# A change to a kernel

A Trainium2 kernel in raw Bass. Each change is traced through the code before it is run; then its result is given, and at the end why.

## The inputs

From the reference program:

~~~python
D_MODEL = 2048
BATCH = 1
SEQ = 256
DEPTH = 2
CTX_LEN = 256
GRID_W = 64
N_EVEN = (DEPTH + 1) // 2
N_ODD = DEPTH // 2
ADA_CHUNKS = 6
NORM_EPS = 1e-6
A_WIDTH = D_MODEL // 2
A_HEAD_DIM = 64
A_HEADS = A_WIDTH // (2 * A_HEAD_DIM)
ROPE_BASE = 10000.0
Q_BLOCK = 128
B_WIDTH = D_MODEL - A_WIDTH
B_HEAD_DIM = 64
B_HEADS = B_WIDTH // B_HEAD_DIM
DECAY_LORA = 64
ICLR_LORA = 64
GATE_LORA = 160
GN_EPS = 64e-5
B_COLS = 3 * B_WIDTH + 2 * DECAY_LORA + 2 * ICLR_LORA + GATE_LORA
IN_COLS = 3 * A_WIDTH + B_COLS
CONV_WIDTH = 31
CONV_CH = D_MODEL
D_FF = 4 * D_MODEL
kernel_name = 'hybrid_diffattn_rwkv7_conformer_dit'
~~~

The reference program's inputs, by name, type and shape:

~~~text
x: float32 [1, 256, 2048]
c: float32 [1, 2048]
ctx: float32 [1, 256, 2048]
c_ctx: float32 [2048]
ada_w: float32 [2, 2048, 12288]
ada_b: float32 [2, 12288]
norm1_g: float32 [2, 2048]
norm2_g: float32 [2, 2048]
mlp_w1: float32 [2, 2048, 8192]
mlp_w2: float32 [2, 8192, 2048]
mix_in_w: float32 [1, 2048, 6560]
mix_out_w: float32 [1, 2048, 2048]
q_norm_g: float32 [1, 64]
k_norm_g: float32 [1, 64]
lambda_q1: float32 [1, 64]
lambda_k1: float32 [1, 64]
lambda_q2: float32 [1, 64]
lambda_k2: float32 [1, 64]
subln_g: float32 [1, 128]
shift_mu: float32 [1, 3488]
decay_w0: float32 [1, 2, 1024]
decay_up: float32 [1, 2, 64, 1024]
iclr_a0: float32 [1, 2, 1024]
iclr_up: float32 [1, 2, 64, 1024]
gate_up: float32 [1, 160, 1024]
k_k: float32 [1, 1024]
k_a: float32 [1, 1024]
r_k: float32 [1, 16, 64]
gn_w: float32 [1, 1024]
gn_b: float32 [1, 1024]
conv_pw1_w: float32 [1, 2048, 4096]
conv_pw1_b: float32 [1, 4096]
conv_dw_w: float32 [1, 31, 2048]
conv_dw_b: float32 [1, 2048]
conv_ln_g: float32 [1, 2048]
conv_ln_b: float32 [1, 2048]
conv_pw2_w: float32 [1, 2048, 2048]
conv_pw2_b: float32 [1, 2048]
~~~

## The kernel

This version passes the check below. Parts that the changes do not touch are left out, as marked.

~~~python
from contextlib import ExitStack
import itertools
import numpy as np
import concourse.bass as bass
from concourse import mybir
ALU = mybir.AluOpType
ACT = mybir.ActivationFunctionType
F32 = mybir.dt.float32
F32R = mybir.dt.float32r
AX_X = mybir.AxisListType.X
P = 128
D = 2048
# ... lines 13 to 16 left out
NB = 512
# ... lines 18 to 20 left out
HEADS = 8
HD = 64
# ... lines 23 to 68 left out
        t = t.reshape(2, P, HD).transpose(1, 0, 2)
        t = np.repeat(t[:, :, None], 2, 2).reshape(P, 2 * 2 * HD)
        return np.concatenate([t, t], 1)
    c["cos"], c["sin"] = lay(cos), lay(sin)
    return {k: np.ascontiguousarray(v, np.float32) for k, v in c.items()}
class Steps:
    def __init__(self, eng, sem):
        self.eng, self.sem, self.base, self.n = eng, sem, 0, 0
    def inc(self, ins):
        ins.then_inc(self.sem, 1)
        self.n += 1
    def wait(self):
        self.eng.wait_ge(self.sem, self.base + self.n)
    def link(self, ins):
        self.inc(ins)
        self.wait()
    def enter(self, i, per):
        self.start, self.per = self.base + self.n, per
        self.base, self.n = i * per + self.start, 0
    def leave(self, trips):
        assert self.n == self.per, ("steps per iteration", self.n)
        self.base, self.n = self.start + trips * self.per, 0
def rows_of(v):
    return v.rearrange("(j p) -> j p", p=P)
P0 = dict(n1g0=0, n1g1=16, n2g0=32, n2g1=48, dwb=64, lng=80, lnb=96)
P0_ROWS = 112
P1 = dict(pw1b=0, mu=32, a0=60, kk=76, ka=84, rk=92, gnw=100, gnb=108)
P1_ROWS = 116
(C_MR, C_MK, C_MV, C_A0, C_A1, C_KK, C_KA, C_RK, C_GW, C_GB) = range(10)
C_HR, C_OR, C_OKA = 10, 13, 16
C_N = 17
# ... lines 100 to 110 stand in the diff
    def __init__(self, reg, off):
        self.reg, self.off = reg, off
    def n(self, per, c=0):
        return self.reg * per + (self.off * per + c)
    def ds(self, n, first=0):
        return bass.ds(self.reg * n + (self.off * n + first), n)
    def next(self):
        return Pass(self.reg, self.off + 1)
    def last(self):
        return Pass(self.reg, self.off - 1)
def rwkv_memory(nc):
    t = {}
    with ExitStack() as s:
        def sb(name, *shape, dt=F32):
            t[name] = s.enter_context(nc.sbuf_tensor("rw_" + name, list(shape), dt))
        sb("smask", P, 2, 4 * P)
        sb("lmask", P, LEVELS, 2, HB)
        sb("tri", P, 2, P + 1)
        sb("blk", P, P)
        sb("table", P, HEADS, C_N)
        sb("cur", P, C_N)
        sb("gn", P, 2)
        sb("bv", P, SEQ)
        sb("rkv", P, 3, 2, SEQ + 2)
        sb("wup", P, 2, P)
        sb("aup", P, P)
        sb("gup", P, 2, P)
        sb("al", P, TOK)
        sb("th", P, 2, TOK)
        sb("sg", P, 2, SEQ)
        sb("r", P, SEQ)
# ... lines 142 to 190 left out
def build_trunk(nc, a, out):
    with ExitStack() as top:
# ... lines 193 to 239 left out
            with ExitStack() as t:
                diag = sb(t, "diag", [P, DIAG_SLOTS, PE_F, P])
            xa = sb(s, "xa", [P, KT, 2, SEQ], F32R)
            xa_hi, xa_lo = xa[:, :, 0, :], xa[:, :, 1, :]
            rdiag = sb(s, "rdiag", [P, 2, P])
            with ExitStack() as t:
                hT_hi = sb(t, "hT_hi", [P, KT, SEQ], F32R)
                hT_lo = sb(t, "hT_lo", [P, KT, SEQ], F32R)
                late = sb(t, "late", [P, NB])
            lpiece = [line[:, 2, :], line[:, 3, :], late[:, :]]
            lacc, lrow = line[:, 0:2, :], rdiag[:, 0, :]
            with ExitStack() as t:
                gpad = sb(t, "gpad", [P, KT, SEQ + 2 * PADW])
                cu = sb(t, "cu", [P, KT, SEQ])
        rw, at = rwkv_memory(nc)
        stage = hbuf[:, 0, :].rearrange("p (b n) -> p b n", n=NB)
        turn = hbuf[:, 1, 0:2 * NB].rearrange("p (s n) -> p s n", n=NB)
        table = lambda n: hbuf[:, 1, 2 * NB + n * P:2 * NB + (n + 1) * P].rearrange("p (t d) -> p t d", d=HD)
        cos_k, sin_k, cos_q, sin_q = table(0), table(1), table(2), table(3)
        gain_k, gain_q = table(4)[:, 0, :], table(4)[:, 1, :]
        head_k = hbuf[:, 1, 0:4 * P].rearrange("p (t n) -> p t n", n=P)
        head_q = hbuf[:, 1, 4 * P:6 * P].rearrange("p (t n) -> p t n", n=P)
        lq = hbuf[:, 1, 2 * NB + 5 * P:2 * NB + 7 * P].rearrange("p (i d) -> p i d", d=HD)
        turn_ss, turn_std = hbuf[:, 1, 4 * NB - P:4 * NB - P + 16], hbuf[:, 1, 4 * NB - P + 16:4 * NB - P + 32]
        sub, lam = hbuf[:, 1, 4 * NB - P + 32:4 * NB - P + 33], hbuf[:, 1, 4 * NB - P + 40:4 * NB - P + 48]
        raw_in = [sem(f"raw_in{c}") for c in range(NCH)]
        hi_done, lo_done = sem("hi_done"), sem("lo_done")
        pe_chunk = sem("pe_chunk")
        pe_ada = sem("pe_ada")
        ada_part = sem("ada_part")
        ada_st = sem("ada_st")
# ... lines 271 to 277 stand in the diff
        COLS = P0_ROWS + P1_ROWS + 2 * 96
        cst_in, cv_in, rows_in, x_in = sem("cst_in"), sem("cv_in"), sem("rows_in"), sem("x_in")
        init_done, sig_done, s_ready = sem("init_done"), sem("sig_done"), sem("s_ready")
        pt_ps, pt_ok = sem("pt_ps"), sem("pt_ok")
        xt_ok = sem("xt_ok")
        ADA_ORDER = [0, 4, 1, 5, 2, 6, 3, 7]
        mt_ps, cols_ok = sem("mt_ps"), sem("cols_ok")
        norm_std, norm_xn, tr_ps, tr_ts, tr_hi, tr_lo = (sem(n) for n in ("norm_std", "norm_xn", "tr_ps", "tr_ts", "tr_hi", "tr_lo"))
        norm_sq, norm_sum = sem("norm_sq"), sem("norm_sum")
        mix_ev_a, mix_ev_d = sem("mix_ev_a"), sem("mix_ev_d")
        mix_st = [sem(f"mix_st{b}") for b in range(4)]
        dve_s, act_s = sem("dve_steps"), sem("act_steps")
        bar = sem("stage_end")
        gate_in = sem("gate_in")
        out_done = sem("out_done")
        pool_go = sem("pool_go")
        w = {"in": a["mix_in_w"][0], "out": a["mix_out_w"][0], "pw1": a["conv_pw1_w"][0], "pw2": a["conv_pw2_w"][0]}
        def ada_src(layer, col):
            return a["ada_w"][layer].rearrange("(p k) n -> p k n", k=KT)[:, :, bass.ds(col, NB)]
        def weight_src(mat, col, n=NB, row=0):
            return mat[bass.ds(row, D), bass.ds(col, n)].rearrange("(k p) n -> p k n", p=P)
        def send(sp, src, n, before, between=None):
            for c in range(NCH):
                if before is not None:
                    kind, i = before
                    if kind == "product":
                        sp.wait_ge(hi_done, i * 4 + (c + 1))
                        sp.wait_ge(lo_done, i * 4 + (c + 1))
                    else:
                        sp.wait_ge(pe_ada, i * 4 + (c + 1))
                sp.dma_start(raw[:, c, :, 0:n], src[:, c * CHUNK:(c + 1) * CHUNK, :]).then_inc(raw_in[c], 16)
                if between:
                    between(c)
        def send_ada(sp, layer, col, before):
            send(sp, ada_src(layer, col), NB, before)
# ... lines 313 to 328 left out
        def act_ada(act, layer, col, q, slot, stored, acc):
            act.wait_ge(pe_ada, q * 4 + 4)
            act.wait_ge(ada_st, stored)
            nc.scalar.activation(part[:, slot, :], ps[:, ADA_ACC[acc], :], ACT.Copy).then_inc(ada_part, 1)
            act.wait_ge(ada_part, q + 1)
            act.dma_start(mod_d[layer, :, bass.ds(col, NB)], part[0:P:32, slot, :]).then_inc(ada_st, 16)
# ... lines 335 to 444 left out
        def act_first_split(act, c):
            act.wait_ge(raw_in[c], ADA_A * 16 + 16)
# ... lines 447 to 503 left out
                n = n0 + i
                act.wait_ge(tr_ts, n + 1)
                nc.scalar.activation(hi(i), tmpa[:, n % 2, :].rearrange("p (a t) -> p a t", a=per), ACT.Copy).then_inc(tr_hi, 1)
        def act_stats(act, q, x, xn, tiles):
            for t in range(tiles):
                ins = nc.scalar.activation(xn[:, t, :], x[:, t, :], ACT.Square, accum_out=small[:, t:t + 1])
            ins.then_inc(norm_sq, 1)
            act.wait_ge(norm_sq, q + 1)
            nc.scalar.activation(small[:, 4:4 + tiles], small[:, 0:tiles], ACT.Sqrt, scale=1.0 / D,
                                 bias=epsc[:, 0:1]).then_inc(norm_std, 1)
        def dve_scale(dve, q, steps, x, xn, tiles):
            dve.wait_ge(norm_std, q + 1)
            steps.link(nc.vector.reciprocal(small[:, 8:8 + tiles], small[:, 4:4 + tiles]))
            for t in range(tiles):
                ins = nc.vector.tensor_scalar(xn[:, t, :], x[:, t, :], small[:, 8 + t:9 + t], None, ALU.mult)
            ins.then_inc(norm_xn, 1)
        def mod_columns(pe, n):
            for m in range(n):
                mm = pe.matmul(ps[:, 6, 32 * m:32 * m + 32], mrow[:, m, :], sel[:, :], start=True, stop=True)
            mm.then_inc(mt_ps, 1)
        def parts_of(layer, chunk):
            return 4 if (layer, chunk) in PARTED else 1
        def load_mod_rows(pool, m, layer, chunk):
            for o in range(2):
                for g in range(parts_of(layer, chunk + o)):
                    r0, col = 32 * g + 16 * o, (chunk + o) * D
                    pool.dma_start(mrow[r0:r0 + 16, m, :], rows_of(mod_d[layer, g, col:col + D])).then_inc(rows_in, 16)
        GATES = [(0, 2), (0, 5), (1, 2), (1, 5)]
        GATE_END = [sum(16 + 16 * parts_of(*x) for x in GATES[:n + 1]) for n in range(4)] + [0]
        def gate_bias(pool, l, c):
            pool.dma_start(gate[:, :], a["ada_b"][l:l + 1, c * D:(c + 1) * D].to_broadcast([P, D])).then_inc(gate_in, 16)
# ... lines 535 to 541 stand in the diff
            eng.wait_ge(bar, 4 * n)
        def mix_bank(m, lane):
            return lane + 4 * (m % 2)
        def mix_out(m):
            if m < 6:
                tts = [2, 3] if m < 2 else [0, 1, 2, 3]
                banks = [0, 2] if m < 2 else [0, 1, 2, 3]
                return [(b, qkv_d[t * P:(t + 1) * P, m * NB:(m + 1) * NB], P, 0) for b, t in zip(banks, tts)]
            res = []
            for j in range(4):
                r0 = (m - 6) * NB + j * P
                rows = min(P, B_COLS - r0)
                t0 = SEQ if m < 8 or r0 >= GL0 else 0
                res.append((j, rwkv_d[r0:r0 + rows, t0:TOK], rows, t0))
            return res
        def mix_groups(m):
            g = []
            for b, dst, rows, t0 in mix_out(m):
                if m < 6:
                    t = (2 + b // 2) if m < 2 else b
                    g.append((False, (0, NB), lambda k, t=t: mx_hi[:, k, t * P:(t + 1) * P],
                              lambda k, t=t: mx_lo[:, k, t * P:(t + 1) * P], ps[:, mix_bank(m, b), :], True))
                else:
                    g.append((True, (b * P, (b + 1) * P), lambda k, t0=t0: mx_hi[:, k, t0:TOK],
                              lambda k, t0=t0: mx_lo[:, k, t0:TOK], ps[:, mix_bank(m, b), 0:TOK - t0], True))
            return g
        def evacuated(m, bank):
# ... lines 569 to 582 stand in the diff
                M_STEPS.append(min(M_STEPS[-1] + STEP_RATE[m], ADA_M * KT))
        M_SUM = {}
        for b in range(ADA_M):
            t = next(j for j in range(len(M_STEPS)) if M_STEPS[j] >= (b + 1) * KT) + 1
            while t % NCH not in (1, 2) or t in M_SUM:
                t += 1
            M_SUM[t] = b
        M_INSIDE = M_SUM
        def load_piece(sp, n):
            b, k = divmod(n, KT)
            layer, col = mix_ada(b)
            if n >= M_BUF:
                sp.wait_ge(macc_ok, n - M_BUF + 1)
            sp.dma_start(piece[n % M_BUF], ada_src(layer, col)[:, k, :]).then_inc(piece_in[n % M_BUF], 16)
        def piece_step(dve, n):
            b, k = divmod(n, KT)
            acc, scale = macc[b % 3], s32[:, k, 0:1]
            dve.wait_ge(piece_in[n % M_BUF], 16 * (n // M_BUF + 1))
            if k == 0:
                if b >= 3:
                    dve.wait_ge(mrow_ps, b - 2)
                nc.vector.tensor_scalar(acc, piece[n % M_BUF], scale, None, ALU.mult).then_inc(macc_ok, 1)
            else:
                dve.wait_ge(macc_ok, n)
                nc.vector.scalar_tensor_tensor(out=acc, in0=piece[n % M_BUF], scalar=scale, in1=acc,
                                               op0=ALU.mult, op1=ALU.add).then_inc(macc_ok, 1)
        def sum_rows(pe, m, c, b):
            pe.wait_ge(macc_ok, (b + 1) * KT)
            if m >= 1:
                pe.wait_ge(mix_ev_a, evacuated(m - 1, c - 1))
            pe_partition_sums(pe, mix_bank(m + 1, c - 1), macc[b % 3]).then_inc(mrow_ps, 1)
        def keep_rows(act, m, c, b):
            layer, col = mix_ada(b)
            act.wait_ge(mrow_ps, b + 1)
            act.wait_ge(mrow_st, 16 * b)
            nc.scalar.activation(mline, ps[:, mix_bank(m + 1, c - 1), 0:P], ACT.Copy).then_inc(mrow_ok, 1)
            act.wait_ge(mrow_ok, b + 1)
            store_rows(act, layer, col, mline).then_inc(mrow_st, 16)
# ... lines 621 to 732 left out
            return x.rearrange("p d (o t) -> p d o t", o=1).to_broadcast([P, x.shape[1], n, x.shape[2]])
        def scores_of(c):
            return rw["scl"][:, c - 2, :, :] if LAT[c] else rw["scc"][:, c, :, :]
        def bt(c, inst):
            return scores_of(c)[:, inst, 2 * P:3 * P] if LAT[c] else scores_of(c)[:, inst, P:2 * P]
        flat = lambda n: rw[n][:, :, :, :].rearrange("p d c s -> p (d c s)")
        lora_in = flat("ep").rearrange("p (j s t) -> p j s t", j=2, s=2)
        gate_rows = flat("en")[:, 0:2 * (SEQ + 2)].rearrange("p (s t) -> p s t", s=2)
        def rwkv_pool(pool, first):
            R = rw["rkv"]
            def load_inputs(x):
                pool.wait_ge(rws["v"], x.n(1, 1))
                pool.wait_ge(rws["z_ps"], x.n(2, 2))
                pool.wait_ge(rws["a_ps"], x.n(2, 2))
                pool.sem_inc(pool_go, 1)
                for j, r0 in ((1, AW), (2, 2 * AW)):
                    pool.dma_start(R[:, j, :, 1:SEQ + 1], rwkv_d[x.ds(P, r0), :].rearrange("p (s t) -> p s t", s=2)).then_inc(rws["in"], 16)
                pool.dma_start(R[:, 0, 1, 1:SEQ + 1], rwkv_d[x.ds(P), SEQ:TOK]).then_inc(rws["in"], 16)
                pool.dma_start(rw["wup"][0:HD, :, :], a["decay_up"][0].rearrange("d r n -> r d n")[:, :, x.ds(P)]).then_inc(rws["in"], 16)
                pool.dma_start(rw["aup"][:, :], a["iclr_up"][0].rearrange("d r n -> (d r) n")[:, x.ds(P)]).then_inc(rws["in"], 16)
                pool.dma_start(rw["wup"][HD:HD + 1, :, :], a["decay_w0"][:, :, x.ds(P)]).then_inc(rws["in"], 16)
            def load_gate_up(x):
                pool.wait_ge(rws["g_ps"], x.n(1, 1))
                pool.sem_inc(pool_go, 1)
                pool.dma_start(rw["gup"][:, 0, :], a["gate_up"][0, 0:P, x.ds(P)]).then_inc(rws["gin"], 16)
                pool.dma_start(rw["gup"][0:32, 1, :], a["gate_up"][0, P:GATE, x.ds(P)]).then_inc(rws["gin"], 16)
            if first:
                load_inputs(Pass(0, 0))
                return
            stage_end(pool, 2)
            with pool.Fori(0, HEADS - 1) as i:
# ... lines 764 to 770 stand in the diff
            for j, r0 in enumerate((WL0, AL0)):
                act.dma_start(lora_in[:, j, :, 1:SEQ + 1], rwkv_d[r0:r0 + P, :].rearrange("p (s t) -> p s t", s=2)).then_inc(rws["lora"], 16)
            act.dma_start(gate_rows[:, 0, 1:SEQ + 1], rwkv_d[GL0:GL0 + P, SEQ:TOK]).then_inc(rws["lora"], 16)
            act.dma_start(gate_rows[0:32, 1, 1:SEQ + 1], rwkv_d[GL0 + P:GL0 + GATE, SEQ:TOK]).then_inc(rws["lora"], 16)
        def act_lora_squash(act):
            W = rws
            act.wait_ge(W["init"], 1)
            nc.scalar.activation(rw["th"][:, 0, :], rw["t12"][:, 0, :], ACT.Tanh).then_inc(W["cst2"], 1)
            act.wait_ge(W["cst2"], 1)
            act.dma_start(rw["th"][0:HD, 1, :], rw["th"][HD:P, 0, :]).then_inc(W["th"], 16)
            act.wait_ge(W["init"], 2)
            nc.scalar.activation(rw["sg"][:, 0, :], rw["t12"][:, 1, 0:SEQ], ACT.Sigmoid).then_inc(W["cst2"], 1)
            nc.scalar.activation(rw["sg"][0:32, 1, :], rw["t12"][0:32, 1, SEQ:TOK], ACT.Sigmoid).then_inc(W["cst2"], 1)
        def act_constant_loads(act):
            for n in ("tri", "blk", "smask", "lmask"):
                t = rw[n]
                dst = t[:, :] if n == "blk" else (t[:, :, :, :] if n == "lmask" else t[:, :, :])
                src = a[n]
                if n == "smask" or n == "tri":
                    src = src.rearrange("p (d n) -> p d n", d=2)
                if n == "lmask":
                    src = src.rearrange("p (l d n) -> p l d n", l=LEVELS, d=2)
                act.dma_start(dst, src).then_inc(rws["cst"], 16)
        def rwkv_act(act, steps, attention):
            W = rws
            four = lambda b: ps[:, b, :].rearrange("p (t s) -> p t s", t=4)
            def rates(x):
                act.wait_ge(W["k"], x.n(1, 1))
                nc.scalar.activation(rw["t12"][:, 0, :], rw["k"][:, :], ACT.Square, scale=rw["cur"][:, C_KK:C_KK + 1]).then_inc(W["sq"], 1)
                for d in range(2):
                    act.wait_ge(W["a_ps"], x.n(2, d + 3))
                    nc.scalar.activation(rw["a"][:, d, :], ps[:, prep_bank(x, d), :], ACT.Sigmoid,
# ... lines 803 to 1242 left out
        def rwkv_pe(pe, attention):
            W = rws
            R = rw
            half = lambda h: slice(h * HD, (h + 1) * HD)
            def rates(x, bank_free):
                pe.wait_ge(W["in"], x.n(96, 96))
                bank_free()
                for d in range(2):
                    pe.matmul(ps[:, prep_bank(x, d), :], R["aup"][half(d), :], R["al"][half(d), :], start=True, stop=True).then_inc(W["a_ps"], 1)
# ... lines 1252 to 1284 left out
            def scores(x, c, first):
# ... lines 1286 to 1290 left out
                for inst in range(4):
# ... lines 1292 to 1296 left out
                    rhs = R["kx"][half(h), d, t, :, :] if LAT[c] else R["kx"][half(h), d, t, 0, :]
                    pe.matmul(ps[:, b, 0:w_], R["bh"][half(h), d, t, :], rhs, start=True, stop=True)
                    pe.matmul(ps[:, b, w_:2 * w_], R["kh"][half(h), d, t, :], rhs, start=True, stop=True).then_inc(W["sc_ps"], 1)
# ... lines 1300 to 1313 left out
            def corners(x, h):
                free_of_scores(x, NTB[h])
                for c in range(4):
                    for d in range(2):
                        t = SCAN[d][c]
                        mm = pe.matmul(ps[late_half(d), NTB[h], c * HB:(c + 1) * HB], R["kx"][half(h), d, t, 0, late_half(d)],
                                       R["bh"][half(h), d, t, own_half(d)], start=(c == 0), stop=True, skip_group_check=True)
# ... lines 1321 to 1417 left out
            def inputs_of(x, c):
                for inst in range(4):
                    d, h = inst // 2, inst % 2
                    mm = pe.matmul(ps[:, RHB[h], d * HD:(d + 1) * HD], bt(c, inst), R["vt"][:, SCAN[d][c], half(h)],
                                   start=(d == 0), stop=(c == 0), skip_group_check=True)
                return mm
            def outputs_of(c):
                for part in range(3):
                    for inst in range(4):
                        d, h = inst // 2, inst % 2
                        t, o = SCAN[d][c], ps[half(h), 2, d * P:(d + 1) * P]
                        l, r = ((R["vt"][:, t, half(h)], R["scl"][:, c - 2, inst, 3 * P:4 * P]),
                                (R["sp"][half(h), (c - 1) % 2, d, :], R["kx"][half(h), d, t, 1, :]),
# ... lines 1431 to 1433 left out
            def scan(x, last):
# ... lines 1435 to 1437 left out
                for c in range(4):
                    if c:
                        pe.wait_ge(W["sp"], x.n(3, c))
                        for inst in range(4):
                            d, h = inst // 2, inst % 2
                            mm = pe.matmul(ps[:, RHB[h], d * HD:(d + 1) * HD], R["kx"][half(h), d, SCAN[d][c], 0, :], R["sp"][half(h), (c - 1) % 2, d, :],
# ... lines 1444 to 1470 left out
                    if c < 3:
                        for inst in range(4):
                            d, h = inst // 2, inst % 2
                            t, o = SCAN[d][c], ps[half(h), 3, d * HD:(d + 1) * HD]
                            pe.matmul(o, R["kht"][:, d, t, half(h)], R["vt"][:, t, half(h)], start=True, stop=False)
                            mm = pe.matmul(o, R["bht"][:, d, t, half(h)], R["u"][:, inst, :], start=False, stop=True)
# ... lines 1477 to 1527 left out
        B_OFF = Q_ALL
# ... lines 1529 to 1540 left out
        MROW_LOADS = sum(parts_of(l, c + o) for l, c in ((0, 3), (1, 0)) for o in range(2))
# ... lines 1542 to 1563 left out
        def late_step(dve, n):
# ... lines 1565 to 1567 left out
            if k == 0:
                if b >= 2:
                    dve.wait_ge(mrow_ps, ADA_M + b - 1)
# ... lines 1571 to 1575 left out
        def late_sum(pe, m, b):
# ... lines 1577 to 1583 left out
            else:
                pe.wait_ge(res_ps, 4 * i + 5)
            if b:
                pe.wait_ge(mrow_ok, ADA_M + b)
            pe_partition_sums(pe, L_BANK[k], lacc[:, b % 2, :]).then_inc(mrow_ps, 1)
        def late_rows(act, m, b):
            act.wait_ge(mrow_ps, ADA_M + b + 1)
            if b:
                act.wait_ge(mrow_st, 16 * (ADA_M + b))
            nc.scalar.activation(lrow, ps[:, L_BANK[m % 8], 0:P], ACT.Copy).then_inc(mrow_ok, 1)
            act.wait_ge(mrow_ok, ADA_M + b + 1)
            store_rows(act, 1, 2 * D + b * NB, lrow).then_inc(mrow_st, 16)
        def sync_rest(sp):
            src = lambda m: ("product", m - 1)
            for e in range(4):
                send(sp, weight_src(w["out"], e * NB), NB, src(M_OUT + e) if e else ("ada", Q_ALL - 1))
            def mlp(l, m0):
                for i in range(Q4):
                    for k in range(8):
                        m = 8 * i + k
                        s_w = weight_src(a["mlp_w1"][l], i * D + k * NB) if k < 4 else weight_src(a["mlp_w2"][l], (k - 4) * NB, NB, i * D)
                        send(sp, s_w, NB, src(m0 + m))
            mlp(0, M_MLP0)
            for n in range(8):
                send(sp, weight_src(w["pw1"], n // 2 * NB + n % 2 * D), NB, src(M_PW1 + n))
            for n in range(4):
                send(sp, weight_src(w["pw2"], n * NB), NB, src(M_PW2 + n))
            mlp(1, M_MLP1)
            for k in range(4):
                sp.wait_ge(res_add, 36 + k + 1)
                sp.dma_start(out[0, :, k * NB:(k + 1) * NB].rearrange("(t p) n -> p t n", p=P), hbuf[:, :, k * NB:(k + 1) * NB]).then_inc(out_done, 16)
# ... lines 1615 to 1621 stand in the diff
            pool.dma_start(hbuf[:, :, :], a["x"][0].rearrange("(t p) d -> p t d", p=P)).then_inc(rest_in, 16)
            pool.wait_ge(mrow_zero, 1)
            load_mod_rows(pool, 0, 0, 3)
            load_mod_rows(pool, 1, 1, 0)
            for j, (n, (l, c)) in enumerate(((4, (0, 5)), (20, (1, 2)), (24, (1, 5)))):
                pool.wait_ge(res_add, n)
                if n == 4:
                    pool.wait_ge(mt_ps, 1)
                    for b in range(L_BUF):
                        load_late(pool, b)
                if n == 20:
                    pool.wait_ge(mrow_st, 16 * (ADA_M + ADA_L))
                gate_bias(pool, l, c)
                for g in range(parts_of(l, c)):
                    gate_part(pool, j + 1, l, c, g)
                if n == 4:
                    for b in range(L_BUF, ADA_L * KT):
                        load_late(pool, b)
                if n == 20:
                    for k in range(4):
                        pool.dma_start(line[0:1, k, :], a["conv_pw2_b"][:, k * NB:(k + 1) * NB]).then_inc(rest_in, 16)
                    pool.wait_ge(tr_ps, TR1 + 8)
                    for o in range(2):
                        pool.dma_start(rdiag[16 * o:16 * o + 16, 0, :], rows_of(mod_d[1, 0, (3 + o) * D:(4 + o) * D])).then_inc(rows_in, 16)
        def act_rest(act, steps):
            stage_end(act, 3)
            def rows_high(c):
                if c < 4:
                    nc.scalar.activation(xa_hi[:, 4 * c:4 * c + 4, :], yT[:, 4 * c:4 * c + 4, :], ACT.Copy).then_inc(ysp_hi, 1)
            rows_high(0)
            act_split(act, M_OUT, M_OUT + B_OFF, NB, lambda c: rows_high(c + 1))
# ... lines 1653 to 1723 left out
        def dve_rest(dve, steps):
# ... lines 1725 to 1756 left out
            def norm(q, tr0, o, m):
                if q == 2:
                    dve.wait_ge(mrow_st, 16 * (ADA_M + ADA_L))
# ... lines 1760 to 1879 left out
        def pe_rest(pe):
# ... lines 1881 to 1903 left out
            def mlp(m0, abase, rbase, tr0):
                for i in range(Q4):
                    for k in range(8):
                        r = 8 * i + k
                        def rows_kept(r=r):
                            if m0 == M_MLP0 and sum(1 for x in L_SUM if x < r):
                                pe.wait_ge(mrow_ok, ADA_M + sum(1 for x in L_SUM if x < r))
# ... lines 1911 to 1935 left out
            pe.wait_ge(mrow_ok, ADA_M + ADA_L)
# ... lines 1937 to 1982 left out
                if n == 1:
                    pe.wait_ge(rows_in, 16 * 19 + 16 * (MROW_LOADS + 2))
                    pe.matmul(ps[:, 6, 0:32], rdiag[0:32, 0, :], sel[0:32, :], start=True, stop=True).then_inc(mt_ps, 1)
            norm(3, TR2)
            mlp(M_MLP1, 16, 24, TR2)
        block = top.enter_context(nc.Block())
        @block.sync
        def _(sp):
            sp.dma_start(cvec[:, 0, :], a["c"].rearrange("a (p k) -> p (a k)", k=KT)).then_inc(cv_in, 16)
            sp.dma_start(cvec[:, 1, :], a["c_ctx"].rearrange("(p k) -> p k", k=KT)).then_inc(cv_in, 16)
            sp.dma_start(ident[:, :], a["ident"]).then_inc(cst_in, 16)
            sp.dma_start(sel[:, :], a["sel"]).then_inc(cst_in, 16)
            sp.dma_start(x4[:, 0:2, :], a["ctx"][0].rearrange("(t p) d -> p t d", p=P)).then_inc(x_in, 16)
            sp.dma_start(x4[:, 2:4, :], a["x"][0].rearrange("(t p) d -> p t d", p=P)).then_inc(x_in, 16)
            for q in range(ADA_A):
                send_ada(sp, 0, ADA_ORDER[q] * NB, ("ada", q - 1) if q else None)
            for m in range(MIX_M):
                n = min(NB, IN_COLS - m * NB)
                def pieces(c, m=m):
                    if m == 1 and c == 0:
                        sp.wait_ge(tr_lo, 16)
                        sp.wait_ge(col_ps, ADA_A)
                        sp.wait_ge(pt_ok, 1)
                        for k in range(M_BUF):
                            load_piece(sp, k)
                    elif m > 1:
                        t = 4 * (m - 2) + c
                        for k in range(M_STEPS[t] + M_BUF, min(M_STEPS[t + 1] + M_BUF, ADA_M * KT)):
                            load_piece(sp, k)
                send(sp, weight_src(w["in"], m * NB, n), n, ("product", m - 1) if m else ("ada", ADA_A - 1), pieces)
            for k in range(M_STEPS[4 * (MIX_M - 2)] + M_BUF, ADA_M * KT):
# ... lines 2014 to 2022 stand in the diff
            pool.wait_ge(init_done, 1)
            rows = [(0, "n1g0", a["norm1_g"][0]), (0, "n1g1", a["norm1_g"][1]), (0, "n2g0", a["norm2_g"][0]),
                    (0, "n2g1", a["norm2_g"][1]), (0, "dwb", a["conv_dw_b"][0]), (0, "lng", a["conv_ln_g"][0]),
                    (0, "lnb", a["conv_ln_b"][0]), (1, "pw1b", a["conv_pw1_b"][0]),
                    (1, "mu", a["shift_mu"][0, 0:27 * P]), (1, "a0", a["iclr_a0"][0].rearrange("d n -> (d n)")),
                    (1, "kk", a["k_k"][0]), (1, "ka", a["k_a"][0]), (1, "rk", a["r_k"][0].rearrange("h n -> (h n)")),
                    (1, "gnw", a["gn_w"][0]), (1, "gnb", a["gn_b"][0])]
            for t, name, v in rows:
                r0 = (P0 if t == 0 else P1)[name]
                pool.dma_start(prow[t][r0:r0 + v.shape[0] // P, :], rows_of(v)).then_inc(rows_in, 16)
            pool.dma_start(prow[1][P1["mu"] + 27:P1["mu"] + 28, 0:32], a["shift_mu"][0:1, 27 * P:B_COLS]).then_inc(rows_in, 16)
            pool.dma_start(dwr, a["conv_dw_w"][0]).then_inc(rows_in, 16)
            for l in range(2):
                pool.dma_start(brow[l][0:96, :], rows_of(a["ada_b"][l])).then_inc(rows_in, 16)
            for src, dst in ((a["cos"], cos_k), (a["sin"], sin_k)):
                pool.dma_start(dst, src.rearrange("p (a n) -> p a n", a=4)[:, 0:2, 0:HD]).then_inc(at_cst, 16)
            pool.dma_start(gain_k, a["k_norm_g"].to_broadcast([P, HD])).then_inc(at_cst, 16)
            pool.dma_start(gain_q, a["q_norm_g"].to_broadcast([P, HD])).then_inc(at_cst, 16)
            for i, n in enumerate(("lambda_q1", "lambda_k1", "lambda_q2", "lambda_k2")):
                pool.dma_start(lq[:, i, :], a[n].to_broadcast([P, HD])).then_inc(at_cst, 16)
            pool.dma_start(sub, a["subln_g"].rearrange("a p -> p a")).then_inc(at_cst, 16)
            for n, (m, banks) in enumerate(TURNS):
                pool.wait_ge(at_rp, n + 1)
                for b, dst, rows, t0 in mix_out(m):
                    if b in banks:
                        pool.dma_start(dst, stage[:, b, :]).then_inc(turn_st, 16)
            pool.wait_ge(turn_st, 32 * len(TURNS))
            pool.wait_ge(at_rp, 7)
            pool.dma_start(head_k, qkv_d[:, AW:AW + P].rearrange("(t p) n -> p t n", p=P)).then_inc(at_head_in, 16)
            pool.dma_start(head_q, qkv_d[SEQ:TOK, 0:P].rearrange("(t p) n -> p t n", p=P)).then_inc(at_head_in, 16)
            for b in range(4):
# ... lines 2054 to 2066 left out
        def _(act):
# ... lines 2068 to 2073 left out
            for q in range(ADA_A):
# ... lines 2075 to 2097 left out
            for m in range(MIX_M):
                if m + 1 < MIX_M:
                    act_split(act, m + 1, ADA_A + m + 1, min(NB, IN_COLS - (m + 1) * NB), lambda c, m=m: rows_at(m, c))
# ... lines 2101 to 2136 left out
            def squares(i):
                act.wait_ge(at_o, i + 1)
                for t in range(2):
                    steps.inc(nc.scalar.activation(A["junk"][:, t, :], ps[:, 5, t * P:(t + 1) * P], ACT.Square,
                                                   accum_out=A["st"][:, 40 + t:41 + t]))
            def root(i):
                steps.wait()
                if i:
                    act.wait_ge(at_on, i)
                nc.scalar.activation(A["st"][:, 46:48], A["st"][:, 40:42], ACT.Sqrt, scale=1.0 / P, bias=epsc[:, 0:1]).then_inc(at_std2, 1)
                act.wait_ge(at_std2, i + 1)
            def attention(first_rates, first_decays, first_exponentials):
                keys(0)
                for n in range(HEADS + 1):
                    if n < HEADS:
                        exponentials(n, (0, 1, 2))
                    if n:
                        first_turned(n - 1)
                    if n == HEADS:
                        first_decays()
                    if n < HEADS:
                        exponentials(n, (3,))
                    if n:
                        squares(n - 1)
                    if n + 1 < HEADS:
                        keys(n + 1)
                    if n:
                        root(n - 1)
                    if n == 5:
                        act_lora_squash(act)
                    elif n == 3:
# ... lines 2168 to 2175 stand in the diff
            act_rest(act, steps)
        @block.vector
        def _(dve):
            steps = Steps(dve, dve_s)
            steps.inc(nc.vector.memset(s32[:, :, :], 0.0))
            steps.inc(nc.vector.memset(ones[:, :], 1.0))
            steps.inc(nc.vector.memset(epsc[:, 0:1], NORM_EPS))
            steps.inc(nc.vector.memset(epsc[:, 1:2], GN_EPS))
            steps.link(nc.vector.memset(hbuf[:, 0, 0:4 * P], 0.0))
            nc.vector.memset(small[:, :], 0.0).then_inc(init_done, 1)
            dve.wait_ge(sig_done, 1)
            dve.wait_ge(cv_in, 32)
            for i in range(2):
                nc.vector.tensor_tensor(s32[:, :, i], cvec[:, i, :], cvec[:, 2 + i, :], ALU.mult).then_inc(s_ready, 1)
            dve.wait_ge(s_ready, 2)
            steps.inc(nc.vector.tensor_tensor(cvec[:, 3, :], cvec[:, 0, :], cvec[:, 2, :], ALU.mult))
            dve_scale(dve, 0, steps, x4, xn4, 4)
            dve.wait_ge(pt_ps, 1)
            steps.inc(nc.vector.tensor_copy(pcol[:, 0, 0:P0_ROWS], ps[:, 6, 0:P0_ROWS]))
            steps.inc(nc.vector.tensor_copy(pcol[:, 1, 0:P1_ROWS], ps[:, 6, P0_ROWS:P0_ROWS + P1_ROWS]))
            steps.inc(nc.vector.tensor_copy(bcol[:, :, :], ps[:, 6, P0_ROWS + P1_ROWS:COLS].rearrange("p (l c) -> p l c", l=2)))
            steps.link(nc.vector.tensor_copy(dwc[:, :, :], ps[:, 7, 0:KT * TAPS].rearrange("p (k t) -> p k t", t=TAPS)))
            nc.vector.tensor_copy(small[:, 31:32], small[:, 30:31]).then_inc(pt_ok, 1)
            dve_first_copies(dve, 0, 10)
            dve_first_columns(dve, steps, 0)
            dve_first_modulate(dve, 0, 4)
            dve_first_copies(dve, 10, 16)
            for p in (1, 2):
                dve_first_columns(dve, steps, p)
                dve_first_modulate(dve, 4 * p, 4 * p + 4)
            dve_split_chunk(dve, 0, 0)
# ... lines 2207 to 2311 left out
        def _(pe):
# ... lines 2313 to 2315 left out
            for q in range(ADA_A):
# ... lines 2317 to 2334 left out
            pe_ada_columns(pe, ADA_A - 1)
            for m in range(MIX_M):
                gs = mix_groups(m)
                banks = [b for b, *_ in mix_out(m)]
                def bank_free(g, m=m, banks=banks):
# ... lines 2340 to 2343 left out
                    elif m == 1:
                        pe.wait_ge(ada_part, ADA_A)
# ... lines 2346 to 2351 left out
                def activations(c, m=m):
                    if 4 * m + c in M_INSIDE:
                        sum_rows(pe, m, c, M_INSIDE[4 * m + c])
                    if m == 0:
                        pe.wait_ge(tr_hi, 4 * c + 4)
                        pe.wait_ge(tr_lo, 4 * c + 4)
                pe_product(pe, m, gs, activations, bank_free)
            stage_end(pe, 1)
            A = at
            def turned(i):
                if i == 0:
                    pe.wait_ge(at_head_in, 32)
                elif i < 4:
                    pe.wait_ge(at_qk_in, 32)
                else:
                    pe.wait_ge(at_head_in, 80)
                k, q = (head_k, head_q) if i == 0 else (A["k"][:, :, i * P:(i + 1) * P], A["q"][:, :, i * P:(i + 1) * P])
                if i >= 2:
                    pe.wait_ge(at_pT_a, i - 1)
                    pe.wait_ge(at_pT_d, i - 1)
                for t in range(4):
                    tr = pe.transpose(ps[:, 0, t * P:(t + 1) * P], k[:, t, :], ident[:, :])
                tr.then_inc(at_tp, 1)
                for t in range(2):
                    tr = pe.transpose(ps[:, 1, t * P:(t + 1) * P], q[:, t, :], ident[:, :])
                tr.then_inc(at_tp, 1)
            def scores(i):
                pe.wait_ge(at_kT, i + 1)
                pe.wait_ge(at_qT, i + 1)
                if i:
                    pe.wait_ge(at_e, i * 4)
# ... lines 2383 to 2389 stand in the diff
                    pe.wait_ge(at_p, i * 2 + (t + 1))
                    for k in range(4):
                        tr = pe.transpose(ps[:, k // 2, (k % 2) * SEQ + t * P:(k % 2) * SEQ + (t + 1) * P],
                                          A["p"][:, t, k * P:(k + 1) * P], ident[:, :])
                tr.then_inc(at_pt, 1)
            def values(i):
                pe.wait_ge(at_pT_a, i + 1)
                pe.wait_ge(at_pT_d, i + 1)
                pe.wait_ge(at_v_in, 16)
                if i:
                    pe.wait_ge(at_y, i)
                for t in range(2):
                    for k in range(4):
                        mm = pe.matmul(ps[:, 5, t * P:(t + 1) * P], A["pT"][:, k, t * P:(t + 1) * P], A["v"][:, k, i * P:(i + 1) * P],
                                       start=(k == 0), stop=(k == 3))
                mm.then_inc(at_o, 1)
            def outputs_turned(i):
                pe.wait_ge(at_on, i + 1)
                for t in range(2):
                    tr = pe.transpose(ps[:, 5, SEQ + t * P:SEQ + (t + 1) * P], A["on"][:, t, :], ident[:, :])
                tr.then_inc(at_ot, 1)
            def attention(first_rates, first_decays, first_norm):
                turned(0)
                for n in range(HEADS + 1):
                    if n < HEADS:
                        scores(n)
                    if n >= 2:
# ... lines 2417 to 2435 stand in the diff
                outputs_turned(HEADS - 1)
            rwkv_pe(pe, attention)
            pe_rest(pe)
_INS = ['x', 'c', 'ctx', 'c_ctx', 'ada_w', 'ada_b', 'norm1_g', 'norm2_g', 'mlp_w1', 'mlp_w2', 'mix_in_w', 'mix_out_w',
        'q_norm_g', 'k_norm_g', 'lambda_q1', 'lambda_k1', 'lambda_q2', 'lambda_k2', 'subln_g', 'shift_mu',
        'decay_w0', 'decay_up', 'iclr_a0', 'iclr_up', 'gate_up', 'k_k', 'k_a', 'r_k', 'gn_w', 'gn_b',
        'conv_pw1_w', 'conv_pw1_b', 'conv_dw_w', 'conv_dw_b', 'conv_ln_g', 'conv_ln_b', 'conv_pw2_w', 'conv_pw2_b']
def kernel(**inputs):
    import concourse.bacc as _bacc
    from concourse.bass_utils import run_bass_kernel_spmd as _run
    nc = _bacc.Bacc("TRN2", target_bir_lowering=False, num_devices=1)
    arrays, aps = {}, {}
    for name, v in [(n, inputs[n]) for n in _INS] + list(shape_constants().items()):
        v = np.ascontiguousarray(v)
        arrays[f"in_{name}_dram"] = v
        aps[name] = nc.dram_tensor(f"in_{name}_dram", v.shape, mybir.dt.from_np(v.dtype), kind="ExternalInput").ap()
    out = nc.dram_tensor("out_0_dram", (1, SEQ, D), F32, kind="ExternalOutput").ap()
    build_trunk(nc, aps, out)
    r = _run(nc, [arrays], core_ids=[0])
    return r.results[0]["out_0_dram"]
~~~

## The check

Each version is built for the chip and then run in the instruction-level simulator with its race detector on. The run must end, and the outputs must be finite and agree with the reference within bounds. A version can fail by a data race, a semaphore race, a deadlock, NaN or inf, wrong values, a read of memory that it has not written, or a refusal by the build. The simulator fills memory that was never written with NaN and refuses most reads of bytes that still belong to an earlier tile. The race detector takes semaphore waits and drains, with what follows from them, as order. Queue order serves between TensorE's matmuls and transposes, except in the row-tile case below; on another engine it does not order a compute instruction's write after an earlier compute instruction's read, whatever the distance. It also counts as data races, when nothing orders them, two engines on one PSUM bank and 32-partition quadrant, reads included; two matmuls from different row tiles of one tiling mode into one bank and quadrant; and two Pool instructions in which different Q7 cores both read or both write the same 16 partitions, the cores being counted from each operand's start partition. A wait on an engine's compute instruction covers its earlier compute instructions. Most reads of SBUF or PSUM bytes last written under another tensor's name are refused, padding included.

## Change 1, to the kernel above

~~~diff
--- before.py
+++ after.py
@@ -100,11 +100,11 @@
 PE_F = 5
 DIAG_SLOTS = 6
 MIX_M = 13
-ADA_A, ADA_T = 8, 1
-ADA_M, M_BUF = 16, 6
+ADA_A, ADA_T = 8, 4
+ADA_M, M_BUF = 20, 6
 ADA_L, L_BUF = 16, 3
 Q_AT = ADA_A
-Q_ALL = Q_AT + ADA_T * HEADS
+Q_ALL = Q_AT + ADA_T
 SCAN = [[0, 1, 2, 3], [1, 0, 3, 2]]
 RW_DVE = 36
 class Pass:
@@ -271,7 +271,7 @@
         col_ps = sem("col_ps")
         piece_in = [sem(f"piece_in{b}") for b in range(M_BUF)]
         mrow_zero = sem("mrow_zero")
-        PARTED = [(0, 2), (0, 3)]
+        PARTED = [(0, 3)]
         late_in = [sem(f"late_in{b}") for b in range(L_BUF)]
         MIX_STEPS = ADA_M * KT
         macc_ok, mrow_ps, mrow_ok, mrow_st = sem("macc_ok"), sem("mrow_ps"), sem("mrow_ok"), sem("mrow_st")
@@ -535,7 +535,7 @@
         def gate_part(pool, n, l, c, g):
             pool.wait_ge(gate_in, GATE_END[n - 1] + (g + 1) * 16)
             if n == 0:
-                pool.wait_ge(ada_st, 16 * 4)
+                pool.wait_ge(mrow_st, 16 * ADA_M)
             pool.dma_start(gate[:, :], mod_d[l, g:g + 1, c * D:(c + 1) * D].to_broadcast([P, D]), accum_op=ALU.add).then_inc(gate_in, 16)
         def stage_end(eng, n):
             eng.drain().then_inc(bar, 1)
@@ -569,14 +569,16 @@
             mine = 0 if bank < 2 else 2
             return sum(1 for n in range(m + 1) for b, *_ in mix_out(n) if mine <= b < mine + 2 and (n < m or b <= bank))
         def mix_ada(b):
-            return (0, (16 + b) * NB) if b < 8 else (1, (b - 8) * NB)
+            if b < 8:
+                return 0, (16 + b) * NB
+            return (1, (b - 8) * NB) if b < 16 else (0, (b - 8) * NB)
         def pe_partition_sums(pe, bank, acc):
             for g in range(4):
                 mm = pe.matmul(ps[32 * g:32 * g + 32, bank, 0:P], ones[:, 0:32], acc[:, g * P:(g + 1) * P], start=True, stop=True)
             return mm
         def store_rows(act, layer, col, rows):
             return act.dma_start(mod_d[layer, 0, col:col + NB].rearrange("(g n) -> g n", g=4), rows[0:P:32, :])
-        STEP_RATE = [3, 1, 7, 4, 4, 8, 3, 3, 7, 7, 7, 8, 8]
+        STEP_RATE = [3, 1, 7, 5, 5, 9, 8, 8, 8, 8, 8, 8, 8]
         M_STEPS = [0]
         for m in range(MIX_M):
             for c in range(NCH):
@@ -764,7 +766,7 @@
                 load_inputs(Pass(i, 1))
                 load_gate_up(Pass(i, 0))
             gate_bias(pool, 0, 2)
-            for g in range(4):
+            for g in range(parts_of(0, 2)):
                 gate_part(pool, 0, 0, 2, g)
             load_gate_up(Pass(0, HEADS - 1))
         def act_lora_loads(act):
@@ -1615,7 +1617,7 @@
             sp.wait_ge(out_done, 64)
         def pool_rest(pool):
             stage_end(pool, 3)
-            pool.wait_ge(ada_st, 16 * HEADS)
+            pool.wait_ge(ada_st, 16 * ADA_T)
             pool.wait_ge(mrow_st, 16 * ADA_M)
             pool.wait_ge(ysp_hi, 4)
             pool.wait_ge(ysp_lo, 4)
@@ -2014,9 +2016,8 @@
                 load_piece(sp, k)
             sp.wait_ge(hi_done, 4 * MIX_M)
             sp.wait_ge(lo_done, 4 * MIX_M)
-            with sp.Fori(0, HEADS) as i:
-                q = i + Q_AT
-                send_ada(sp, 0, i * NB + Q_AT * NB, ("ada", q - 1))
+            for i in range(ADA_T):
+                send_ada(sp, 0, (16 - ADA_T + i) * NB, ("ada", Q_AT + i - 1))
             sync_rest(sp)
         @block.gpsimd
         def _(pool):
@@ -2168,8 +2169,9 @@
                         act_constant_loads(act)
                     if n == HEADS:
                         first_exponentials()
-                    if n < HEADS:
-                        act_ada(act, 0, (n + Q_AT) * NB, n + Q_AT, 0, n * 16, 0)
+                    if n < HEADS and n % 2:
+                        i = n // 2
+                        act_ada(act, 0, (16 - ADA_T + i) * NB, i + Q_AT, 0, i * 16, 0)
                     if n == HEADS - 1:
                         first_rates()
             rwkv_act(act, steps, attention)
@@ -2383,7 +2385,8 @@
                 for n, (h, t) in enumerate([(0, 0), (0, 1), (1, 0), (1, 1)]):
                     pe.matmul(ps[:, SC_BANKS[n], :], A["qT"][h * HD:(h + 1) * HD, t * P:(t + 1) * P],
                               A["kT"][h * HD:(h + 1) * HD, :], start=True, stop=True).then_inc(at_sc, 1)
-            def weights(i, c):
+            def weights(n, half):
+                i, c = n // 2, 2 * (n % 2) + half
                 pe_ada_chunk(pe, i + Q_AT, i + (Q_AT + MIX_M), c, 0, i + Q_AT)
             def maps_turned(i):
                 for t in range(2):
@@ -2417,19 +2420,16 @@
                         outputs_turned(n - 2)
                     if n < HEADS:
                         weights(n, 0)
-                        weights(n, 1)
                     if n:
                         maps_turned(n - 1)
                     if n < HEADS:
-                        weights(n, 2)
+                        weights(n, 1)
                     if n == HEADS:
                         first_decays()
                     if n:
                         values(n - 1)
                     if n + 1 < HEADS:
                         turned(n + 1)
-                    if n < HEADS:
-                        weights(n, 3)
                     if n == HEADS - 1:
                         first_rates()
                 first_norm()
~~~

### Trace

1. The diff, hunk by hunk.
 - Constants: `ADA_T` 8 to 4 (now a block total), `ADA_M` 16 to 20, `Q_ALL` 16 to 12.
 - `PARTED` loses (0, 2), so `parts_of(0, 2)` is 1.
 - `gate_part` with n == 0 waits on `mrow_st` at 16 * 20 = 320 instead of `ada_st` at 64.
 - `mix_ada` gains b = 16..19, layer 0, column blocks 8..11.
 - `STEP_RATE` is retuned, which alters `M_STEPS`, `M_SUM`, `piece` slots and `macc` timing.
 - `rwkv_pool`: one `gate_part` for (0, 2) instead of four.
 - `pool_rest` waits `ada_st` at 64 instead of 128.
 - Sync: four `send_ada` of column blocks 12..15 instead of a `Fori` of eight.
 - ACT: `act_ada` on odd n only.
 - PE: `weights(n, half)` issues two chunks per head instead of four.

2. Do the column blocks cover layer 0? Before, attention made blocks 8..15 (chunks 2 and 3). Now attention makes (16 - 4 + i) = 12..15, chunk 3, and `mix_ada(16..19)` gives (b - 8) = 8..11, chunk 2. `store_rows` writes only row 0 of `mod_d[layer]`, which agrees with `parts_of(0, 2)` = 1. The bias plus one accumulate therefore names the right data, and coverage is complete on paper.

3. Is the attention pipeline of four blocks consistent? `weights`: n = 0 gives i = 0, c = 0, 1; n = 1 gives c = 2, 3; n = 4 gives i = 2, c = 0, 1; n = 7 gives i = 3, c = 2, 3. `act_ada` runs at n = 1, 3, 5, 7 with i = 0..3 and waits `pe_ada` at (i + 8) * 4 + 4: 36, 40, 44, 48. The PE chunks printed total 8 * 4 + 4 * 4 = 48. `ada_st` waits are 0, 16, 32, 48 and the end value is 64, which is what `pool_rest` asks. These counts agree.

4. Could that pipeline cycle? At n = 2, PE's first chunk of block 9 may need ACT's evacuation of block 8, which ACT issues at n = 1. That evacuation needs `weights(1, 1)`, issued before `values(0)` and `turned(2)` on PE. ACT's `keys(2)` before it may need `turned(2)`, also issued within PE's n = 1. Everything needed lies earlier on PE, so no cycle shows.

5. Are the raw buffers counted right? Sync sends 8 ada blocks, 13 products, then 4 blocks. `send_ada` i waits on ("ada", 7 + i): i = 0 asks 29..32 of `pe_ada`, i = 3 asks 41..44. `B_OFF = Q_ALL` = 12 makes the first output product index 13 + 12 = 25, equal to 8 + 13 + 4. `sync_rest` uses ("ada", 11). The sequence closes.

6. What does the new `STEP_RATE` do to `M_STEPS`? There are four chunks per product (`hi_done` counts i * 4 + c + 1) and KT = 2048 / 128 = 16, with cap 20 * 16 = 320. At the ends of products 0..12 the values are 12, 16, 44, 64, 84, 120, 152, 184, 216, 248, 280, 312, 320. The cap is first reached at index 49 (312 + 8). All 320 steps fit.

7. Are all 320 pieces loaded? At m = 12 sync reaches piece `M_STEPS[44]` + 6 = 286 (exclusive); the tail loop takes 286..319. Load n waits `macc_ok` at n - 5: load 6 asks 1, load 319 asks 314. The six slots are reused only after the step that read them.

8. Does each block get its partition sum? `M_SUM` takes the first j with `M_STEPS[j] >= (b + 1) * KT`, adds 1, then advances while `t % NCH not in (1, 2) or t in M_SUM`.
 - b = 0: j = 8, t = 9. b = 1: j = 11, 12 moves to 13. b = 2: j = 13, t = 14. b = 3: 17. b = 4: j = 20, t = 21.
 - b = 5: 96, j = 22 (102), 23 moves to 25. b = 6: j = 24, 25 taken, 26. b = 7: 128, j = 25, 26 taken, 29.
 - b = 8: j = 27, 28, 29 taken, 30. b = 9: j = 29, 30 taken, 33. b = 10: 34. b = 11: j = 33, 34 taken, 37. b = 12: 38. b = 13: 41. b = 14: 42. b = 15: 45. b = 16: 46.
 - b = 17: 288, j = 45, 46 taken, 49. b = 18: 304, j = 47, 48, 49 taken, 50.
 - b = 19: 320, j = 49, 50 taken; 51 has remainder 3, 52 has 0, so 53.
 Thus `M_SUM[53] = 19`.

9. Is position 53 ever visited? PE tests `if 4 * m + c in M_INSIDE` with m in 0..12 and c in 0..3, so the largest position is 51. After the product loop the printed code goes straight to `stage_end(pe, 1)`, with no tail of sums. The old rates gave b = 14 at j = 47, hence 49, and b = 15 at j = 49, hence 50: all inside. The new schedule leaves block 19 without `sum_rows`.

10. What follows? `mrow_ps` gets 19 increments during the mix. `keep_rows` for block 19 would need `mrow_ps` at 20. If ACT's left-out `rows_at` skips it, `mrow_st` stops at 19 * 16 = 304; if ACT does call it, ACT blocks. Either way 320 is not reached there.

11. Who needs 320? `gate_part(pool, 0, 0, 2, 0)` waits `mrow_st` at 16 * 20 = 320 in `rwkv_pool`, before `load_gate_up(Pass(0, HEADS - 1))`. The only other producers of `mrow_st` are `late_rows`, in the rest stage; their pieces are issued by `pool_rest`, behind this very wait on the Pool queue, after `stage_end(pool, 3)`, which needs four engines' `bar`. Late rows therefore cannot supply the missing 16. The last head's `gup` load never issues.

12. Could DVE block sooner? Block 19 starts at step 304, position 47, and needs `mrow_ps` at 17, met by b = 16 at position 46. Block 12 starts at position 33 and needs the sum of b = 9 at 33, whose split DVE made four positions earlier. Neither stalls.

13. Weighing: the counts of the attention pipeline close, and no new unordered access appears. The missing sum of block 19 is fixed by build-time arithmetic and holds on every schedule. No printed builder assertion checks it. The forecast is a run that stops with Pool waiting for 320 on `mrow_st` and the others waiting behind it.

Verdict before the run: it deadlocks (chance of passing: 4 in 100).

### Result

The version deadlocked.

~~~text
DeadlockException: Deadlock detected!
simulate(): machine quiescent with 7 timeline(s) still parked — deadlock:
  Core 0: PL waits for ACT, ACT waits for PL.
  The program has branches, so an instruction said to be still to come may never run.
  Core 0: PL is stuck at I-2046 (DMACopy, kernel.py:539): mrow_st (Sem124) is 304 and must be >= 320. ACT I-4227 (DMACopy, kernel.py:580) would add 16, but comes 103 instructions after I-4062, where ACT is stuck; 15 more instructions would add to it.
  Core 0: ACT is stuck at I-4062 (Activation, kernel.py:1652): stage_end (Sem153) is 9 and must be >= 12. PL I-2051 (Drain, just before kernel.py:1624) would add 1, but comes 4 instructions after I-2046, where PL is stuck; 2 more instructions would add to it.
  Core 0: SP is stuck at I-950 (EventSemaphore, just before kernel.py:308): hi_done (Sem104) is 52 and must be >= 53. ACT I-4065 (Activation, kernel.py:340) would add 1, but comes 2 instructions after I-4062, where ACT is stuck; 319 more instructions would add to it.
  Core 0: DVE is stuck at I-9109 (TensorTensor, kernel.py:1113): rw_g_ps (Sem227) is 8 and must be >= 9. PE I-19714 (Matmult, kernel.py:1387) would add 1, but comes 2 instructions after I-19712, where PE is stuck.
  Core 0: PE is stuck at I-19712 (EventSemaphore, just before kernel.py:1386): rw_gin (Sem187) is 224 and must be >= 256. PL I-2049 (DMACopy, kernel.py:759) would add 16, but comes 2 instructions after I-2046, where PL is stuck; 1 more instruction would add to it.
~~~

## Trying a fix

Steps 8 and 9 found it: `M_SUM` puts block 19 at position 53, outside 0..51. Nineteen row stores leave `mrow_st` at 304, so Pool's `gate_part` wait for 320 never ends. The retuned `STEP_RATE` reaches only 93 at index 21, so position 22 stays unused.

~~~diff
--- before.py
+++ after.py
@@ -579,5 +579,5 @@
         def store_rows(act, layer, col, rows):
             return act.dma_start(mod_d[layer, 0, col:col + NB].rearrange("(g n) -> g n", g=4), rows[0:P:32, :])
-        STEP_RATE = [3, 1, 7, 5, 5, 9, 8, 8, 8, 8, 8, 8, 8]
+        STEP_RATE = [3, 1, 7, 5, 6, 8, 8, 8, 8, 8, 8, 8, 8]
         M_STEPS = [0]
         for m in range(MIX_M):
~~~

`M_STEPS` now reaches 88 at index 20 and 96 at 21, and still 120 at 24. Block 5 takes position 22; blocks 6 to 19 take 25, 26, 29, 30 and onward in pairs to 49, 50. Twenty sums give 320. Accumulators free no later, and the old kernel also used positions 49 and 50. The remaining risk is a left-out count or a later fault that the deadlock hid. Chance of passing: 87 in 100.

The patched version passed the check.

The run confirms that twenty sums suffice and that no later fault was hidden; the patched version was not run on a chip. The patch cures the fault: block 19's sum is now issued, and Pool's wait for 320 stays as it was. The sums that move to other positions wait for other counts of `mix_ev_a`, since `sum_rows` takes that count from the position. It gives up no part of the change, and only moves one step per chunk from product 5 to product 4. A builder assertion that every `M_SUM` key is below `4 * MIX_M` would guard later retunings.

## Why change 1 failed

The rule comes from the code: every key of `M_SUM` must be a position that the product loop visits, because PE tests `4 * m + c in M_INSIDE` there and no sum follows the loop. Before the change the rates put the last two of the 16 blocks on the last two admissible positions, which protected these lines. A chip would hang too, since every store that could still add to the count lies behind Pool's own wait.

The trace in hindsight. The forecast was right, for the real cause. Steps 8 and 9 decided it.

Step 1 is false in "`ADA_T` 8 to 4": the diff changes it from 1 to 4. The `Q_ALL` change from 16 to 12 is still correct.

Step 10 left open whether ACT would block on block 19. The result shows ACT parked at `stage_end`, so ACT skipped that block.

Steps 4 and 12 rested partly on left-out lines, ACT's `keys` and the positions at which DVE runs its steps. The first run got past both places, with DVE stopped only at `rw_g_ps`, and the patched version ran to the end.

To carry over. When a change raises the number of blocks placed by a search such as `M_SUM`, or retunes its rates, run the search to the last block and compare its position with the largest index the consuming loop visits. Then compare the resulting increments with each wait on the full count.
